# A change to a kernel

A Trainium2 kernel in raw Bass. Each change is traced through the code before it is run; then its result is given, and at the end why.

## The inputs

From the reference program:

~~~python
D_MODEL = 1024
BATCH = 1
SEQ = 512
DEPTH = 2
CTX_LEN = 256
GRID_W = 64
N_MIXERS = 3
EXPAND = 2
D_INNER = EXPAND * D_MODEL
EPS = 1e-6
DIFF_DH = 64
DIFF_VDH = 2 * DIFF_DH
DIFF_HEADS = D_INNER // DIFF_VDH
ATTN_QBLOCK = 128
ROPE_THETA = 10000.0
NA_DH = 64
NA_HEADS = D_INNER // NA_DH
NA_WIN_H = 8
NA_WIN_W = 16
NA_QCB = NA_WIN_W
NA_BAND = 2 * NA_WIN_W
NA_NCB = GRID_W // NA_QCB
MLSTM_HEADS = 4
MLSTM_DH = D_INNER // MLSTM_HEADS
MLSTM_CONV = 4
MLSTM_CONV_PAD = (2, 1)
QKV_BLOCK = 4
QKV_NBLK = D_INNER // QKV_BLOCK
MLSTM_CHUNK = 64
F32 = jnp.float32
CHUNK = 64
N_META = 16
PAD = 2 * CHUNK - N_META
LEAD = PAD + N_META
Q_BLOCK = 128
N_A_LAYERS = DEPTH // 2
N_B_LAYERS = DEPTH - N_A_LAYERS
NEG = -1e30
DN_HEADS = D_MODEL // 128
DN_DK = 128
DN_DV = 128
DN_KW = DN_HEADS * DN_DK
DN_VW = DN_HEADS * DN_DV
CONV_K = 4
MLA_HEADS = D_MODEL // 128
QK_NOPE = 128
QK_ROPE = 64
QK_DIM = QK_NOPE + QK_ROPE
V_HEAD = 128
MLA_VW = MLA_HEADS * V_HEAD
KV_RANK = D_MODEL // 4
def setup_inputs(seed=0):
    out = dict(first_inputs(seed))
    for name, value in second_inputs(seed + 1).items():
        if name != "x":
            out[name + "_2"] = value
    return out
def setup_inputs(seed=0):
    import zlib
    import numpy as np
    out = dict(_drawn_inputs(seed))
    spreads = {}
    factors = {'mod_b': 2.733,
     'norm_g': 8.0,
     'a_qn_g': 8.0,
     'a_kn_g': 8.0,
     'a_lam': 8.0,
     'a_subln_g': 8.0,
     'b_qn_g': 8.0,
     'b_kn_g': 8.0,
     'b_rpb': 8.0,
     'a_norm_2': 6.797,
     'a_o_gain_2': 8.0,
     'kv_norm_2': 8.0,
     'kv_latent_norm_2': 8.0,
     'k_gain_2': 8.0,
     'b_norm_2': 8.0,
     'b_q_latent_norm_2': 8.0,
     'b_q_gain_2': 8.0}
    for name, (base, spread) in spreads.items():
        noise = np.random.default_rng([zlib.crc32(name.encode()), seed]).standard_normal(out[name].shape)
        drawn = base * np.exp(spread * noise) if base else spread * noise
        out[name] = jnp.asarray(drawn.astype(out[name].dtype))
    for name, factor in factors.items():
        out[name] = (out[name] * factor).astype(out[name].dtype)
    return out
~~~

## The kernel

This version passes the check below. Parts that the changes do not touch are left out, as marked.

~~~python
from contextlib import ExitStack
import numpy as np
import concourse.bass as bass
from concourse import mybir
F32 = mybir.dt.float32
BF16 = mybir.dt.bfloat16
ALU = mybir.AluOpType
ACT = mybir.ActivationFunctionType
AX_X = mybir.AxisListType.X
P = 128
D = 1024
KD = D // P
# ... lines 13 to 284 left out
class DiffMixer:
# ... lines 286 to 387 left out
    def tensor(self, pe):
        nc, s = self.nc, self.s
        def project(x, a0, a1):
            b, t = x // NT, x % NT
            if a0 == 0:
                if t == 0:
                    pe.wait_ge(self.w_loaded[b % 2], 16 * (b // 2 + 1))
                if x >= 2:
                    pe.wait_ge(self.evac, x - 1)
            w = s.w[:, b % 2, :].rearrange("p (a n) -> p a n", a=KD)
            for a in range(a0, a1):
                ins = nc.tensor.matmul(s.psP[:, x % 2, :], s.uT[:, a, t * P:(t + 1) * P], w[:, a, :],
                                       start=(a == 0), stop=(a == KD - 1))
            if a1 == KD:
                ins.then_inc(self.done, 1)
# ... lines 403 to 485 left out
        for i, x, y in self.turns():
            if i == 0:
                pe.wait_ge(opening.late_rows, len(opening.late_place))
            if i is not None:
                scores(i)
            if x is not None:
                opening.tensor_before(pe, x)
                project(x, 0, 6)
            if y is not None:
                out_part(y, 0, 6)
            if i is not None:
# ... lines 497 to 499 left out
            if x is not None:
                project(x, 6, KD)
                opening.tensor_after(pe, x)
            if y is not None:
                out_part(y, 6, KD)
            if i is not None:
# ... lines 506 to 513 left out
    def scalar(self, act):
# ... lines 515 to 557 left out
        for i, x, y in self.turns():
# ... lines 559 to 565 left out
            if last is not None:
                squares(last)
            if i is not None:
                exponentials(i)
            if x is not None and x >= 2:
                copy_heads(x - 2)
            if i is not None:
# ... lines 573 to 618 left out
    def vector(self, dve):
# ... lines 620 to 651 left out
        def evacuate(x):
# ... lines 653 to 657 left out
            elif kind == "z":
# ... lines 659 to 714 left out
        for i, x, y in self.turns():
# ... lines 716 to 719 left out
            if i is None:
                opening.late_vector(dve, x)
            last = self.STEPS - 1 if y == 0 else (x - 1 if x else None)
            heads = last is not None and self.step(last)[1] in "kq"
            if i is not None:
# ... lines 725 to 727 left out
            if i is not None:
                weights(i)
            if last is not None:
# ... lines 731 to 1040 left out
class NearMixer:
# ... lines 1042 to 1147 left out
    def load(self, sp, b, n):
# ... lines 1149 to 1152 left out
        elif b:
# ... lines 1154 to 1205 left out
    def tensor(self, pe, order, table_out):
        nc, s, norm, H = self.nc, self.s, self.norm, self.H
        def project(m):
            j, a = divmod(m, 4)
            x, p = j // 7, self.ORDER[j % 7]
            g, kind, pr = self.step(x)
            b, first, _ = self.chunk(x)
            if a == 0:
                if j >= 4:
                    pe.wait_ge(self.parts, self.read(j - 4))
                if first and p in (1, 2, 3):
                    pe.wait_ge(self.w_in_sem[p - 1], 16 * (b + 1))
                if first and p in (6, 7, 4):
                    pe.wait_ge(self.ts, 4 * b + {6: 2, 7: 3, 4: 4}[p])
                if b == 0:
                    if p == 1:
                        pe.wait_ge(norm.dve_done, 2 * pr + 1)
                    elif p == 2:
                        pe.wait_ge(norm.act_done, 2 * pr + 1)
                    elif p in (6, 3, 7):
                        pe.wait_ge(norm.sums, 4 * pr + {6: 2, 3: 3, 7: 4}[p])
                    elif p == 4:
                        pe.wait_ge(norm.act_done, 2 * pr + 2)
            if p in (1, 2, 4, 7):
                k, t = {1: (a, 0), 2: (4 + a, 0), 4: (4 + a, 1), 7: (a, 1)}[p]
                tokens = s.uT[:, k, :].rearrange("p (i t n) -> p i t n", t=2, n=P)[:, :, t, :]
            else:
                tokens = s.us[:, {5: 0, 6: 1, 3: 2}[p], a, :, :]
            if p in (1, 2, 3, 7):
                k, c = {1: (a, 0), 2: (4 + a, 0), 3: (4 + a, 1), 7: (a, 1)}[p]
                w = s.w[:, k, H * c:H * (c + 1)]
            else:
                w = s.wt[:, {5: 0, 6: 1, 4: 2}[p], a, :]
            if kind == "z":
                lhsT, rhs = w[:, pr * P:(pr + 1) * P], tokens[:, 0:2, :]
                out = s.psP[:, j % 4, 0:H].rearrange("p (i n) -> p i n", n=P)
            else:
                lhsT, rhs, out = tokens[:, pr, :], w, s.psP[:, j % 4, 0:H]
            ins = nc.tensor.matmul(out, lhsT, rhs, start=(a == 0), stop=(a == 3))
            if a == 3:
                ins.then_inc(self.done, 1)
# ... lines 1247 to 1261 left out
        def products(m0, m1):
            for m in range(m0, m1):
                if m < self.PRODUCTS:
                    project(m)
# ... lines 1266 to 1438 left out
    def weight_sum(self, dve, b, n):
# ... lines 1440 to 1447 left out
        elif n == 2:
# ... lines 1449 to 1451 left out
        elif n == 3:
# ... lines 1453 to 1472 left out
    def add_part(self, dve, j):
# ... lines 1474 to 1488 left out
        elif p == 2:
            dve.wait_ge(self.parts, n + 1)
            nc.vector.tensor_tensor(c11, part, ps, ALU.add).then_inc(self.parts, 1)
        elif p == 6:
            nc.vector.tensor_tensor(part, part, ps, ALU.add).then_inc(self.parts, 1)
        elif p == 5:
            dve.wait_ge(self.parts, n + 3)
            nc.vector.tensor_tensor(c22, part, ps, ALU.add).then_inc(self.parts, 1)
        elif p == 3:
            dve.wait_ge(self.parts, n + 4)
            nc.vector.tensor_tensor(c12, c22, ps, ALU.add).then_inc(self.parts, 1)
        elif p == 7:
# ... lines 1501 to 1505 left out
    def add_parts(self, dve, i, early):
        for j in (self.early if early else self.late)[i]:
# ... lines 1508 to 1513 left out
            elif first and p in (2, 6):
# ... lines 1515 to 1520 left out
            elif n:
# ... lines 1522 to 1845 left out
                ins = nc.vector.tensor_scalar(s.uT[:, b, chunk_cols(t)], self.place(t, b), self.gcol[:, b:b + 1], None, ALU.mult)
            ve.done(ins, "uT%d" % t)
        normed(0)
        for t in range(1, CH):
            normed(t)
            evacuate(t - 1)
        evacuate(LT)
        dve.wait_ge(te.sem, te.at("taps"))
        ve.done(nc.vector.tensor_copy(s.cw[:, :, :, :].rearrange("p c h k -> p (c h k)"), s.ps[:, 4, 0:96]), "cw")
        dve.wait_ge(self.const_in, 16 * self.N_CONST)
        chain.mark(nc.vector.tensor_scalar(self.gain, self.gain, 0.5, None, ALU.mult))
        chain.mark(nc.vector.tensor_copy(s.neg[:, :], self.neg))
    def gates_T(self, pe):
        nc, s, ac, te = self.nc, self.s, self.ac, self.te
        pe.wait_ge(ac.sem, ac.at("gates"))
        pe.wait_ge(self.ve.sem, self.ve.at("memsets"))
        for t in range(CH):
            ins = nc.tensor.transpose(s.ps[0:chunk_len(t), 7, t * 16:(t + 1) * 16], self.gates[:, chunk_cols(t)],
                                      s.ident[0:16, 0:16])
        te.done(ins, "gates_T")
    def vector_gates(self, dve):
        nc, s, te, ac, ve, row, chain = self.nc, self.s, self.te, self.ac, self.ve, self.row, self.chain
        dve.wait_ge(te.sem, te.at("gates_T"))
        ve.done(nc.vector.tensor_tensor(row(TMP), self.ba_ps[:, 1], self.dtb.unsqueeze(2).to_broadcast([P, NH, CH]), ALU.add), "x")
        dve.wait_ge(ve.sem, ve.at("x"))
        chain.step(nc.vector.tensor_scalar(row(G), row(TMP), -1.0, None, ALU.mult))
        ve.done(nc.vector.tensor_tensor(row(G), row(G), row(TMP), ALU.min), "absx")
        dve.wait_ge(ac.sem, ac.at("exp_alog"))
        ve.done(nc.vector.tensor_scalar(row(G), row(G), 1.0, None, ALU.add), "onep")
        dve.wait_ge(ac.sem, ac.at("ln"))
        chain.step(nc.vector.scalar_tensor_tensor(row(G), row(TMP), 0.0, row(G), ALU.max, ALU.add))
        ve.done(nc.vector.scalar_tensor_tensor(row(G), row(G), -1.0, self.alog.unsqueeze(2).to_broadcast([P, NH, CH]),
                                               ALU.mult, ALU.mult), "gmul")
        dve.wait_ge(ve.sem, ve.at("gmul"))
        ve.done(nc.vector.tensor_scalar(s.sm[:, G, :, 0], s.sm[:, G, :, 0], self.valid, None, ALU.mult), "g")
        ve.done(nc.vector.tensor_scalar(row(BETA), row(BETA), 0.5, 0.5, ALU.mult, ALU.add), "beta")
    def scalar_gates(self, act):
        nc, ve, row = self.nc, self.ve, self.row
        ac = self.ac
        act.wait_ge(ve.sem, ve.at("x"))
        ac.done(nc.scalar.activation(row(BETA), self.ba_ps[:, 0], ACT.Tanh, scale=0.5), "beta_tanh")
        act.wait_ge(ve.sem, ve.at("absx"))
        ac.done(nc.scalar.activation(row(G), row(G), ACT.Exp), "exp_x")
        act.wait_ge(self.const_in, 16 * self.N_CONST)
        ac.done(nc.scalar.activation(self.alog, self.alog, ACT.Exp), "exp_alog")
        act.wait_ge(ve.sem, ve.at("onep"))
        ac.done(nc.scalar.activation(row(G), row(G), ACT.Ln), "ln")
    def gate_sums(self, pe):
        nc, s, ac, ve, te = self.nc, self.s, self.ac, self.ve, self.te
        pe.wait_ge(ve.sem, ve.at("g"))
        g = self.row(G).rearrange("p h t -> p (h t)")
        nc.tensor.matmul(s.ps[:, 6, 0:NH * CH], s.masks[:, 0, :], g, start=True, stop=True)
        te.done(nc.tensor.matmul(s.ps[:, 6, NH * CH:2 * NH * CH], s.masks[:, LEVELS + 1, :], g, start=True, stop=True), "sums")
    def vector_decays(self, dve):
        nc, s, te, ac, ve, row, chain = self.nc, self.s, self.te, self.ac, self.ve, self.row, self.chain
        dve.wait_ge(te.sem, te.at("sums"))
        ve.done(nc.vector.tensor_copy(row(GC), self.sums_ps[:, 0]), "gc")
        dve.wait_ge(ve.sem, ve.at("gc"))
        ve.done(nc.vector.tensor_tensor(row(GL), self.sums_ps[:, 1], row(GC), ALU.subtract), "gdec")
        dve.wait_ge(ac.sem, ac.at("egl"))
        chain.mark(nc.vector.memset(row(QUARTER), 0.25))
        chain.mark(nc.vector.tensor_scalar(row(NBETA), row(BETA), -1.0, None, ALU.mult))
        chain.mark(nc.vector.tensor_scalar(row(NGC), row(GC), -1.0, None, ALU.mult))
        chain.mark(nc.vector.tensor_scalar(row(EG), row(EG), 0.5, None, ALU.mult))
        chain.mark(nc.vector.memset(s.ps[:, 6, 0:2 * CH], 0.0))
        chain.settle()
        ve.done(nc.vector.tensor_scalar(row(EDEC), row(EDEC), 0.5, None, ALU.mult), "facs")
    def scalar_decays(self, act):
        nc, ve, row = self.nc, self.ve, self.row
        ac = self.ac
        act.wait_ge(ve.sem, ve.at("gdec"))
        ac.done(nc.scalar.activation(row(EG), row(GC), ACT.Exp), "eg")
        ac.done(nc.scalar.activation(row(EDEC), row(GL), ACT.Exp), "edec")
        ac.done(nc.scalar.activation(row(EGL), self.sums_ps[:, 1], ACT.Exp), "egl")
    def gates_done(self, pe):
        pe.wait_ge(self.ve.sem, self.ve.at("facs"))
def load_head(sp, dst, w, h, w_in):
    for i in range(4):
        cols = slice((h + i * NH) * P, (h + i * NH + 1) * P)
        sp.dma_start(dst[:, :, i, :], w[:, cols].rearrange("(a p) n -> p a n", p=P)).then_inc(w_in[h % 2], 16)
# ... lines 1926 to 1931 stand in the diff
    def __init__(self, nc, sem, s, a, h2, h3, w_in, prepare):
        self.nc, self.s, self.a, self.h2, self.h3, self.w_in = nc, s, a, h2, h3, w_in
        self.prepare = prepare
        names = ("z", "z_copied", "conv", "conv_tanh", "silu", "gate_tanh", "gated_z")
        (self.z, self.zc, self.cn, self.ct, self.si, self.gt, self.gz) = (sem("dh_" + n) for n in names)
        names = ("squares", "square_sums", "sums_eps", "rstd", "factors", "log_decays", "decays", "kk",
                 "system", "kq", "attention", "keys_T", "keys_scaled", "values_T", "values_scaled", "first_level",
                 "first_inverse_T", "first_inverse", "first_copied")
        (self.sq, self.sm, self.se, self.rs, self.fa, self.gr, self.dm, self.kk, self.lt, self.kq, self.at,
         self.tk, self.kd, self.tv, self.vb, self.b1, self.x1, self.x1T, self.x1c) = (sem("df_" + n) for n in names)
        names = ("level", "bx", "bx_copied", "x", "xT", "x_subtracted", "xT_subtracted", "u0", "u0_scaled", "wT",
                 "wT_copied")
        (self.bt, self.bx, self.bc, self.xx, self.xt, self.xs, self.xts, self.u0, self.u0s, self.wd,
         self.wdc) = (sem("ds_" + n) for n in names)
        names = ("state_products", "u", "outputs", "state", "outputs_copied", "squares", "rstd_order", "rstd", "scaled",
                 "scaled_T", "gated")
        (self.ws, self.us, self.oo, self.st, self.oc, self.os, self.cr, self.cs, self.y, self.yT,
         self.fin) = (sem("dc_" + n) for n in names)
        self.wo_in, self.pm, self.pa, self.stored = (sem("do_" + n) for n in ("w_in", "part", "added", "stored"))
        self.parts = [(n, t, 0, NH - 2) for t in range(1, CH) for n in range(2)]
        self.rest = [(n, 0, 0, NH) for n in range(2)] + [(n, t, NH - 2, NH) for t in range(1, CH) for n in range(2)]
        self.OPEN = 7
        self.begun = [(k, e) for e in range(NH - 1) for k in range(2)] + [(k, NH - 2) for k in range(2, self.OPEN)]
        self.main = slice(N_META, TOK)
        self.first = slice(0, N_META)
    def turns(self):
        return range(-2, NH + 1)
    def heads(self, i):
        return [h if 0 <= h < NH else None for h in (i, i + 1, i + 2, i - 1)]
    def part_at(self, i, g):
        q = {1: 0, 3: 1, 4: 2, 5: 3, 7: 4, 9: 5, 10: 6, 11: 7}
        return q.get(g) if i == NH - 1 else None
    def level(self, g):
        return 2 + g // 2
    def out_bank(self, q):
        k = q - len(self.parts)
        return 4 + q % 3 if k < 0 else k % self.OPEN
    def chunks(self, l):
        return range(int(2 ** (l - 1) >= N_META), CH)
    def place(self, main, first, t):
        ps = self.s.ps
        return ps[0:N_META, first[0], first[1]:first[1] + N_META] if t == 0 else ps[:, main, (t - 1) * P:t * P]
    def sync(self, sp):
        s, w = self.s, self.a["a_w_in_2"][0]
        for h in range(2, NH):
            sp.wait_ge(self.z, 8 * (h - 1))
            load_head(sp, s.w[h % 2], w, h, self.w_in)
        w_out = self.a["a_w_out_2"][0].rearrange("(h p) n -> p h n", p=P)
        for n in range(2):
            sp.wait_ge(self.z, 8 * (NH - 1 + n))
            sp.dma_start(s.wo[n], w_out[:, :, n * BANK:(n + 1) * BANK]).then_inc(self.wo_in, 16)
        for k, (n, t, _, _) in enumerate(self.rest):
            sp.wait_ge(self.pa, len(self.parts) + k + 1)
            cols, r = slice(n * BANK, (n + 1) * BANK), chunk_cols(t)
            sp.dma_start(self.h3[r, cols], s.rows[0:chunk_len(t), t, cols]).then_inc(self.stored, 16)
# ... lines 1987 to 1997 stand in the diff
                    pe.wait_ge(self.zc, 6 * h0 + x0 + 1)
# ... lines 1999 to 2008 stand in the diff
            pe.wait_ge(self.sq, 2 * h + 2)
            if h:
                pe.wait_ge(self.x1c, h)
            if h >= 2:
                pe.wait_ge(self.u0s, h - 1)
            for r in range(2):
                for t in range(CH):
                    ins = nc.tensor.matmul(ps[0:chunk_len(t), 6, r * CH + t:r * CH + t + 1], s.sq[:, r, chunk_cols(t)],
                                           s.masks[:, LEVELS + 1, 0:1], start=True, stop=True)
            ins.then_inc(self.sm, 1)
        def log_decays(h):
            pe.wait_ge(self.se, h + 1)
            for t in range(CH):
                n = chunk_len(t)
                out = self.place(5, (6, P), t)
                nc.tensor.matmul(out, s.ident16[0:n, 0:n], s.neg[0:n, 0:n], start=True, stop=False)
                ins = nc.tensor.matmul(out, s.sm[0:n, G, h, t:t + 1].to_broadcast([n, n]), s.masks[0:n, 0, 0:n],
                                       start=False, stop=True)
            ins.then_inc(self.gr, 1)
        def key_products(h):
            pe.wait_ge(self.dm, h + 1)
            for t in range(CH):
                k = s.ck[:, h % 2, chunk_cols(t)]
                ins = nc.tensor.matmul(self.place(5, (6, P), t), k, k, start=True, stop=True)
            ins.then_inc(self.kk, 1)
        def query_products(h):
            pe.wait_ge(self.lt, h + 1)
            for t in range(CH):
                ins = nc.tensor.matmul(self.place(5, (6, P), t), s.ck[:, h % 2, chunk_cols(t)], s.cq[:, h % 4, chunk_cols(t)],
                                       start=True, stop=True)
            ins.then_inc(self.kq, 1)
        def token_rows(src, done):
            for t in range(CH):
                n = chunk_len(t)
                out = ps[0:N_META, 6, P:2 * P] if t == 0 else ps[:, 5, (t - 1) * P:t * P]
                ins = nc.tensor.transpose(out, src[:, chunk_cols(t)], s.ident[:, :])
            ins.then_inc(done, 1)
        def keys_T(h):
            pe.wait_ge(self.at, h + 1)
            token_rows(s.ck[:, h % 2, :], self.tk)
        def values_T(h):
            pe.wait_ge(self.kd, h + 1)
            pe.wait_ge(self.si, 3 * h + 3)
            token_rows(s.cv[:, h % 2, :], self.tv)
        def first_inverse(h):
            pe.wait_ge(self.vb, h + 1)
            pe.wait_ge(self.x1, h + 1)
            for t in range(CH):
                n = chunk_len(t)
                ins = nc.tensor.transpose(self.place(5, (6, P), t), s.XT[0:n, h % 2, chunk_cols(t)], s.ident[0:n, 0:n])
            ins.then_inc(self.x1T, 1)
        fold = {0: sums, 1: log_decays, 2: key_products, 4: query_products, 6: keys_T, 8: values_T, 10: first_inverse}
        def level_products(h, l):
            pe.wait_ge(self.bt, 6 * h + l - 1)
            if l == 2:
                pe.wait_ge(self.x1c, h + 1)
                if h:
                    pe.wait_ge(self.xts, 6 * h)
            else:
                pe.wait_ge(self.xs, 5 * h + l - 2)
                pe.wait_ge(self.xts, 6 * h + l - 2)
            for t in self.chunks(l):
                n, cols = chunk_len(t), chunk_cols(t)
                ins = nc.tensor.matmul(self.place(0, (3, 0), t), s.BT[0:n, cols], s.X[0:n, h % 2, cols], start=True, stop=True)
            ins.then_inc(self.bx, 1)
        def inverse_products(h, l):
            pe.wait_ge(self.bc, 6 * h + l - 1)
            if l == 2 and h:
                pe.wait_ge(self.wdc, h)
                pe.wait_ge(self.u0s, h)
            def x_product(t):
                n, cols = chunk_len(t), chunk_cols(t)
                return nc.tensor.matmul(self.place(1, (3, 16), t), s.XT[0:n, h % 2, cols], s.BX[0:n, cols],
                                        start=True, stop=True)
            def xT_product(t):
                n, cols = chunk_len(t), chunk_cols(t)
                return nc.tensor.matmul(self.place(2, (3, 32), t), s.BX[0:n, cols], s.XT[0:n, h % 2, cols],
                                        start=True, stop=True)
            if self.chunks(l)[0] == 0:
                x_product(0)
# ... lines 2089 to 2108 left out
                ins = nc.tensor.matmul(ps[:, 1, (t - 1) * P:t * P], s.kbe[:, h % 2, (t - 1) * P:t * P],
                                       s.XT[:, h % 2, chunk_cols(t)], start=True, stop=True)
            ins.then_inc(self.wd, 1)
        def scan(h, kind, t):
            n, j = chunk_len(t), CH * h + t
            rows = slice(0, n)
            if kind == "w":
                pe.wait_ge(self.oc, j)
                if t == 1:
                    pe.wait_ge(self.wdc, h + 1)
                nc.tensor.matmul(ps[:, 7, 0:P], s.wdT[:, (t - 1) * P:t * P], s.state[:, :], start=True, stop=True
                                 ).then_inc(self.ws, 1)
                return
            if t == 0:
                pe.wait_ge(self.u0s, h + 1)
                if h:
                    pe.wait_ge(self.fin, CH * h)
                u = s.u0[0:n, 0:P]
            else:
                pe.wait_ge(self.us, LT * h + t)
                if t >= 2:
                    pe.wait_ge(self.fin, CH * h + t - 1)
                u = s.u[:, t % 2, :]
                nc.tensor.matmul(ps[:, 7, P:2 * P], s.cq[:, h % 4, chunk_cols(t)], s.state[:, :], start=True, stop=True)
            if t < LT:
                nc.tensor.matmul(ps[:, 7, 2 * P:3 * P], s.kd[rows, h % 3, t * P:(t + 1) * P], u, start=True, stop=True)
            nc.tensor.matmul(ps[rows, 7, 0:P], s.attT[rows, h % 3, chunk_cols(t)], u, start=True, stop=True
                             ).then_inc(self.oo, 1)
        def gated_T(h, t):
            n, j = chunk_len(t), CH * h + t
            pe.wait_ge(self.y, j + 1)
            pe.wait_ge(self.oc, CH * h + min(t + 2, CH))
            if t == 4:
                pe.wait_ge(self.fin, j)
            nc.tensor.transpose(ps[:, 7, 3 * P:3 * P + n], s.y[0:n, t % 2, :], s.ident[0:n, 0:n]).then_inc(self.yT, 1)
        def begin_rest(j):
            k, e = self.begun[j]
            n, t, e0, _ = self.rest[k]
            if j == 0:
                pe.wait_ge(self.wdc, NH)
                pe.wait_ge(self.u0s, NH)
                pe.wait_ge(self.bc, 6 * NH)
                pe.wait_ge(self.xts, 6 * NH)
                pe.wait_ge(self.pa, len(self.parts))
            nc.tensor.matmul(ps[0:chunk_len(t), self.out_bank(len(self.parts) + k), :], s.yT[:, e, chunk_cols(t)],
                             s.wo[n][:, e, :], start=(e == e0), stop=False)
        def end_rest(k):
            n, t, e0, e1 = self.rest[k]
            if k >= self.OPEN:
                pe.wait_ge(self.pa, len(self.parts) + k - self.OPEN + 1)
            for e in range(e0 if k >= self.OPEN else e1 - 1, e1):
                ins = nc.tensor.matmul(ps[0:chunk_len(t), self.out_bank(len(self.parts) + k), :], s.yT[:, e, chunk_cols(t)],
                                       s.wo[n][:, e, :], start=(e == e0), stop=(e == e1 - 1))
            ins.then_inc(self.pm, 1)
        def out_products(k, n, t, e0, e1):
            b = self.out_bank(k)
            if k >= 3:
                pe.wait_ge(self.pa, k - 2)
            elif k == 0:
                pe.wait_ge(self.wo_in, 32)
                pe.wait_ge(self.gz, 2 * NH)
            else:
                pe.wait_ge(self.x1c, NH)
            m = chunk_len(t)
            for e in range(e0, e1):
                ins = nc.tensor.matmul(ps[0:m, b, :], s.yT[:, e, chunk_cols(t)], s.wo[n][:, e, :], start=(e == e0),
                                       stop=(e == e1 - 1))
            ins.then_inc(self.pm, 1)
        for i in self.turns():
            hs, hf, hp, hc = self.heads(i)
            for g in range(self.SLOTS):
                if hs is not None:
                    (inverse_products if g % 2 else level_products)(hs, self.level(g))
                if hc is not None:
                    if g in self.GATED_T:
                        gated_T(hc, self.GATED_T[g])
                    if g in self.SCAN:
                        scan(hc, *self.SCAN[g])
                    if hc == NH - 1:
                        for j in range(2 * g, min(2 * g + 2, len(self.begun))):
# ... lines 2189 to 2195 stand in the diff
                    if hp == 0 and self.PIECE[g] == 3:
                        self.prepare.gate_sums(pe)
                q = self.part_at(i, g)
                if q is not None:
                    out_products(q, *self.parts[q])
            if hs is not None:
                solved_products(hs)
        pe.wait_ge(self.fin, CH * NH)
        for k in range(len(self.rest)):
            end_rest(k)
    def scalar(self, act):
        nc, s = self.nc, self.s
        ps = s.ps
        half = TOK // 2
        def copy_piece(h, x):
            i, part = divmod(x, 2)
            act.wait_ge(self.z, 8 * h + x + 1)
            if i < 3:
                if h:
                    act.wait_ge(self.cn, 12 * (h - 1) + 4 * (i + 1))
                nc.scalar.copy(s.zp[:, i, 3 + part * half:3 + (part + 1) * half], ps[:, 4, 0:half]).then_inc(self.zc, 1)
            else:
                if h:
                    act.wait_ge(self.gz, 2 * (h - 1) + part + 1)
                nc.scalar.activation(s.thg[:, part * half:(part + 1) * half], ps[:, 4, 0:half], ACT.Tanh, scale=0.5
                                     ).then_inc(self.gt, 1)
        def tanh(h, i):
            act.wait_ge(self.cn, 12 * h + 4 * (i + 1))
            if 3 * h + i:
                act.wait_ge(self.si, 3 * h + i)
            nc.scalar.activation(s.th[:, :], s.ct[:, (3 * h + i) % 2, :], ACT.Tanh, scale=0.5).then_inc(self.ct, 1)
        def squares(h, r):
            act.wait_ge(self.si, 3 * h + r + 1)
            if h:
                act.wait_ge(self.sm, h)
            x = s.cq[:, h % 4, :] if r == 0 else s.ck[:, h % 2, :]
            nc.scalar.activation(s.sq[:, r, :], x, ACT.Square, scale=0.5).then_inc(self.sq, 1)
        def decays(h):
            act.wait_ge(self.gr, h + 1)
            if h:
                act.wait_ge(self.at, h)
            for t in range(CH):
                n = chunk_len(t)
                ins = nc.scalar.activation(s.dm[0:n, chunk_cols(t)], self.place_of(t), ACT.Exp, bias=s.sm[0:n, NGC, h, t:t + 1])
            ins.then_inc(self.dm, 1)
        def copy_first(h):
            act.wait_ge(self.x1T, h + 1)
            if h >= 2:
                act.wait_ge(self.bx, 6 * (h - 1))
            nc.scalar.copy(s.X[0:N_META, h % 2, self.first], self.place_of(0))
            nc.scalar.copy(s.X[:, h % 2, self.main], ps[:, 5, :]).then_inc(self.x1c, 1)
        def copy_level(h, l):
            act.wait_ge(self.bx, 6 * h + l - 1)
            if 6 * h + l > 2:
                act.wait_ge(self.xt, 6 * h + l - 2)
            if self.chunks(l)[0] == 0:
                nc.scalar.copy(s.BX[0:N_META, self.first], ps[0:N_META, 3, 0:N_META])
            nc.scalar.copy(s.BX[:, self.main], ps[:, 0, :]).then_inc(self.bc, 1)
        def copy_wT(h):
            act.wait_ge(self.wd, h + 1)
            if h:
                act.wait_ge(self.ws, LT * h)
            nc.scalar.copy(s.wdT[:, :], ps[:, 1, :]).then_inc(self.wdc, 1)
        def out_squares(h, t):
            n, j = chunk_len(t), CH * h + t
            act.wait_ge(self.oc, j + 1)
            if j:
                act.wait_ge(self.os, j)
            if j >= 2:
                act.wait_ge(self.cs, j - 1)
            nc.scalar.activation(s.dump[0:n], s.o[0:n, t % 2, :], ACT.Square, scale=s.fac[0:n, h % 4, FS_ROW, t:t + 1],
                                 accum_out=s.tiny[0:n, 64 + j % 2:65 + j % 2]).then_inc(self.os, 1)
        for i in self.turns():
            hs, hf, hp, hc = self.heads(i)
            for g in range(self.SLOTS):
                if hs is not None and g % 2 == 0:
                    copy_level(hs, self.level(g))
                if hc is not None and g in self.SCAN and self.SCAN[g][0] == "o":
                    out_squares(hc, self.SCAN[g][1])
                if hf is not None:
                    if g == 1:
                        decays(hf)
# ... lines 2278 to 2284 stand in the diff
                        if hp == 0 and self.PIECE[g] == 4:
                            self.prepare.scalar_decays(act)
                    if g in (5, 7, 11):
                        tanh(hp, (5, 7, 11).index(g))
                    if g in (8, 9):
                        squares(hp, g - 8)
            if hs is not None:
                copy_wT(hs)
    def place_of(self, t):
        return self.place(5, (6, P), t)
    def gpsimd(self, pool):
        nc, s = self.nc, self.s
        def rstd(h):
            rs = s.tiny[:, 10:20]
            pool.wait_ge(self.se, h + 1)
            if h:
                pool.wait_ge(self.fa, 5 * h)
            nc.gpsimd.tensor_tensor(rs, s.tiny[:, 0:10], s.half[:, :], ALU.pow).then_inc(self.rs, 1)
        def out_rstd(h, t):
            n, j = chunk_len(t), CH * h + t
            x = s.tiny[0:n, 68 + j % 2:69 + j % 2]
            pool.wait_ge(self.os, j + 1)
            if j >= 2:
                pool.wait_ge(self.y, j - 1)
            nc.gpsimd.tensor_tensor(x, s.tiny[0:n, 64 + j % 2:65 + j % 2], s.eps[0:n, 0:1], ALU.add).then_inc(self.cr, 1)
            pool.wait_ge(self.cr, 2 * j + 1)
            nc.gpsimd.tensor_tensor(x, x, s.half[0:n, 0:1], ALU.pow).then_inc(self.cr, 1)
            pool.wait_ge(self.cr, 2 * j + 2)
            nc.gpsimd.tensor_tensor(x, x, s.fac[0:n, h % 4, FQ_ROW, t:t + 1], ALU.mult).then_inc(self.cs, 1)
        for i in self.turns():
            hs, hf, hp, hc = self.heads(i)
            for g in range(self.SLOTS):
                if hc is not None and g in self.SCAN and self.SCAN[g][0] == "o":
                    out_rstd(hc, self.SCAN[g][1])
                if hf is not None and g == 0:
                    rstd(hf)
    def vector(self, dve):
        nc, s = self.nc, self.s
        ps = s.ps
        half = TOK // 2
        main, first = self.main, self.first
        by_chunk = lambda x: x.rearrange("p (t d) -> p t d", d=P)
        mask = lambda l: s.masks[:, l:l + 1, :].to_broadcast([P, LT, P])
        def conv(h, i, k):
            out = s.ct[:, (3 * h + i) % 2, :]
            j = 12 * h + 4 * i + 3 - k
            if k == 3:
                dve.wait_ge(self.zc, 6 * h + 2 * i + 2)
                if 3 * h + i >= 2:
                    dve.wait_ge(self.si, 3 * h + i - 1)
                nc.vector.tensor_scalar(out, s.zp[:, i, 3:3 + TOK], s.cw[:, i, h, 3:4], None, ALU.mult).then_inc(self.cn, 1)
            else:
                dve.wait_ge(self.cn, j)
                nc.vector.scalar_tensor_tensor(out, s.zp[:, i, k:k + TOK], s.cw[:, i, h, k:k + 1], out, ALU.mult,
                                               ALU.add).then_inc(self.cn, 1)
        def silu(h, i):
            out = (s.cq[:, h % 4, :], s.ck[:, h % 2, :], s.cv[:, h % 2, :])[i]
            dve.wait_ge(self.ct, 3 * h + i + 1)
            if i == 0 and h >= 4:
                dve.wait_ge(self.oo, CH * (h - 3))
            if i == 1 and h >= 2:
                dve.wait_ge(self.tk, h - 1)
            if i == 2 and h >= 2:
                dve.wait_ge(self.tv, h - 1)
            nc.vector.scalar_tensor_tensor(out, s.th[:, :], 1.0, s.ct[:, (3 * h + i) % 2, :], ALU.add, ALU.mult
                                           ).then_inc(self.si, 1)
        def gate(h, part):
            dve.wait_ge(self.gt, 2 * h + part + 1)
            cols = slice(part * half, (part + 1) * half)
            nc.vector.scalar_tensor_tensor(s.yT[:, h, cols], s.thg[:, cols], 1.0, ps[:, 4, 0:half], ALU.add, ALU.mult
                                           ).then_inc(self.gz, 1)
        def sums(h):
            dve.wait_ge(self.sm, h + 1)
            if h:
                dve.wait_ge(self.rs, h)
                dve.wait_ge(self.fa, 5 * h)
            nc.vector.tensor_scalar(s.tiny[:, 0:10], ps[:, 6, 0:10], EPS, None, ALU.add).then_inc(self.se, 1)
        def factors(h):
            f = s.fac[:, h % 4, :, :]
            rq, rk, k2 = s.tiny[:, 10:15], s.tiny[:, 15:20], s.tiny[:, 5:10]
            dve.wait_ge(self.rs, h + 1)
            if h >= 4:
                dve.wait_ge(self.y, CH * (h - 3))
                dve.wait_ge(self.cs, CH * (h - 3))
            nc.vector.tensor_tensor(f[:, 0:4, :], s.sm[:, 0:4, h, :], rk.unsqueeze(1).to_broadcast([P, 4, CH]), ALU.mult
# ... lines 2370 to 2387 left out
        def first_level(h):
            dve.wait_ge(self.lt, h + 1)
            nc.vector.tensor_tensor(s.B1[0:N_META, first], s.LT[0:N_META, h % 2, first], s.masks[0:N_META, 1, 0:N_META], ALU.mult)
            nc.vector.tensor_tensor(by_chunk(s.B1[:, main]), by_chunk(s.LT[:, h % 2, main]), mask(1), ALU.mult
                                    ).then_inc(self.b1, 1)
        def first_inverse(h):
            dve.wait_ge(self.b1, h + 1)
# ... lines 2395 to 2490 left out
        for i in self.turns():
            hs, hf, hp, hc = self.heads(i)
            for g in range(self.SLOTS):
                if hp is not None and g == self.SLOTS - 1:
                    gate(hp, 0)
                if hs is not None:
                    if g % 2:
                        inverse(hs, self.level(g))
                    elif g < self.SLOTS - 2:
                        level(hs, self.level(g) + 1)
                if hc is not None:
# ... lines 2502 to 2507 left out
                if hf is not None:
# ... lines 2509 to 2516 left out
                if hp == 0 and g == 3:
                    self.prepare.vector_gates(dve)
                if hp == 0 and g == 7:
                    self.prepare.vector_decays(dve)
                if hp is not None:
                    for at, x in ((4, 0), (6, 1), (10, 2)):
                        if g in (at, at + 1):
                            for k in (3, 2) if g == at else (1, 0):
                                conv(hp, x, k)
                    if g in (6, 8):
                        silu(hp, (g - 6) // 2)
                q = self.part_at(i, g)
                if q is not None:
                    out_add(q, *self.parts[q][0:2])
            if hf is not None:
                level(hf, 2)
            if hs is not None:
# ... lines 2534 to 2536 left out
def delta_layer(nc, sem, s, a, h2, h3, w_in, ahead):
    prepare = DeltaPrepare(nc, sem, s, a, h2, w_in, ahead)
    mixer = DeltaMixer(nc, sem, s, a, h2, h3, w_in, prepare)
    with nc.Block() as block:
        @block.sync
        def _(sp):
            prepare.sync(sp)
            mixer.sync(sp)
        @block.tensor
        def _(pe):
            prepare.tensor(pe)
            mixer.tensor(pe)
        @block.scalar
        def _(act):
            prepare.scalar(act)
            mixer.scalar(act)
        @block.gpsimd
        def _(pool):
            prepare.gpsimd(pool)
            mixer.gpsimd(pool)
        @block.vector
        def _(dve):
            prepare.vector(dve)
# ... lines 2560 to 2628 left out
class LatentMixer:
# ... lines 2630 to 2695 left out
    def gate_products(self, pe, i):
# ... lines 2697 to 2701 left out
        elif i == 6:
            pe.wait_ge(ve.sem, ve.at("qpT%d" % (LT - 1)))
        elif i == 7:
# ... lines 2705 to 3119 left out
class LatentAttention:
# ... lines 3121 to 3153 left out
    def tensor(self, pe):
# ... lines 3155 to 3157 left out
        def scores(u):
            h, t = units[u]
            if self.prior[u] is not None:
# ... lines 3161 to 3192 left out
        def project(i, h):
            n, t = self.out_tiles[i]
            if h == 0:
                if t == 0:
                    pe.wait_ge(self.mixer.wo_in[n], 16)
                if i >= 4:
                    pe.wait_ge(self.added, i - 3)
            if i < 2 and h >= NH - 2:
                pe.wait_ge(self.y_done, h + 1)
            ins = nc.tensor.matmul(s.ps[:, (i + 1) % 4, :], self.yT[:, h, t * P:(t + 1) * P], s.wo[n][:, h, :],
                                   start=(h == 0), stop=(h == NH - 1))
            if h == NH - 1:
                ins.then_inc(self.mm, 1)
# ... lines 3206 to 3217 left out
        for h in range(NH - 1):
            project(0, h)
        for piece in range(4):
            values(NH - 1, piece)
        for h in range(NH - 1):
            project(1, h)
        project(0, NH - 1)
        project(1, NH - 1)
        for i in range(2, len(self.out_tiles)):
            for h in range(NH):
                project(i, h)
# ... lines 3229 to 3346 left out
def program(nc, a, upto=4):
    with ExitStack() as top:
# ... lines 3349 to 3351 left out
        h2 = a.get("h2") or nc.dram_tensor("h2", (N_LAT, D), F32, kind="Internal").ap()
# ... lines 3353 to 3408 left out
~~~

## The check

Each version is built for the chip and then run in the instruction-level simulator with its race detector on. The run must end, and the outputs must be finite and agree with the reference within bounds. A version can fail by a data race, a semaphore race, a deadlock, NaN or inf, wrong values, a read of memory that it has not written, or a refusal by the build. The simulator fills memory that was never written with NaN and refuses most reads of bytes that still belong to an earlier tile. The race detector takes semaphore waits and drains, with what follows from them, as order. Queue order serves between TensorE's matmuls and transposes, except in the row-tile case below; on another engine it does not order a compute instruction's write after an earlier compute instruction's read, whatever the distance. It also counts as data races, when nothing orders them, two engines on one PSUM bank and 32-partition quadrant, reads included; two matmuls from different row tiles of one tiling mode into one bank and quadrant; and two Pool instructions in which different Q7 cores both read or both write the same 16 partitions, the cores being counted from each operand's start partition. A wait on an engine's compute instruction covers its earlier compute instructions. Most reads of SBUF or PSUM bytes last written under another tensor's name are refused, padding included.

## Change 1, to the kernel above

~~~diff
--- before.py
+++ after.py
@@ -1926,6 +1926,7 @@
 class DeltaMixer:
     SLOTS = 2 * (LEVELS - 1)
     PIECE = {1: 0, 3: 1, 4: 2, 5: 3, 7: 4, 9: 5, 10: 6, 11: 7}
+    SPLIT = 7
     SCAN = {0: ("o", 0), 1: ("w", 1), 2: ("o", 1), 3: ("w", 2), 4: ("o", 2), 5: ("w", 3), 6: ("o", 3), 7: ("w", 4),
             8: ("o", 4)}
     GATED_T = {3: 0, 5: 1, 7: 2, 9: 3, 10: 4}
@@ -1987,11 +1988,11 @@
     def tensor(self, pe):
         nc, s = self.nc, self.s
         ps = s.ps
-        def project(h, x):
+        def project(h, x, b0=0, b1=KD):
             i, half = divmod(x, 2)
             if x == 0:
                 pe.wait_ge(self.w_in[h % 2], 64 * (h // 2 + 1))
-            if 8 * h + x:
+            if b0 == 0 and 8 * h + x:
                 before = 8 * h + x - 1
                 h0, x0 = divmod(before, 8)
                 if x0 < 6:
@@ -1999,10 +2000,11 @@
                 else:
                     pe.wait_ge(self.gz, 2 * h0 + x0 - 5)
             n = TOK // 2
-            for b in range(KD):
+            for b in range(b0, b1):
                 ins = nc.tensor.matmul(ps[:, 4, 0:n], s.w[h % 2][:, b, i, :], s.uT[:, b, half * n:(half + 1) * n],
                                        start=(b == 0), stop=(b == KD - 1))
-            ins.then_inc(self.z, 1)
+            if b1 == KD:
+                ins.then_inc(self.z, 1)
         def sums(h):
             if h == 0:
                 self.prepare.gates_done(pe)
@@ -2189,7 +2191,11 @@
                             begin_rest(j)
                 if hf is not None and g in fold:
                     fold[g](hf)
-                if hp is not None and g in self.PIECE:
+                if hp is not None and g == self.SPLIT:
+                    project(hp, self.PIECE[g], 0, KD // 2)
+                elif hp is not None and g == self.SPLIT + 1:
+                    project(hp, self.PIECE[g - 1], KD // 2, KD)
+                elif hp is not None and g in self.PIECE:
                     project(hp, self.PIECE[g])
                     if hp == 0 and self.PIECE[g] == 0:
                         self.prepare.gates_T(pe)
@@ -2278,7 +2284,9 @@
                     if g == 10:
                         copy_first(hf)
                 if hp is not None:
-                    if g in self.PIECE:
+                    if g == self.SPLIT + 1:
+                        copy_piece(hp, self.PIECE[g - 1])
+                    elif g in self.PIECE and g != self.SPLIT:
                         copy_piece(hp, self.PIECE[g])
                         if hp == 0 and self.PIECE[g] == 2:
                             self.prepare.scalar_gates(act)
~~~

### Trace

1. Hunks in order.
 - Class constants: `SPLIT = 7` is added; `PIECE` is unchanged, so `PIECE[7]` is 4 and slot 8 has no piece.
 - `project(h, x, b0=0, b1=KD)`: the wait on the previous piece is taken only if `b0 == 0`. Touches PSUM bank 4, `w_in`, `zc`, `gz`.
 - The matmul loop runs `range(b0, b1)`; `z` is incremented only if `b1 == KD`.
 - Tensor slot loop: slot 7 issues b 0..3 of piece 4, slot 8 issues b 4..7, and other slots go to the old branch, which also holds `gates_T` and `gate_sums`.
 - Scalar slot loop: slot 8 calls `copy_piece(hp, PIECE[7])`; slot 7 is excluded from the old branch, which also holds `scalar_gates` and `scalar_decays`.

2. Range of slots. The counts `6 * h + l - 1` with `level(g) = 2 + g // 2` give six levels for each head, so `SLOTS` is 12 and g runs 0..11. That agrees with `PIECE` keys up to 11. Slot 8 exists in every turn, so the second half is always issued for each hp from 0 to NH-1 (turns i = -2 to NH-3).

3. Is the accumulation group in bank 4 broken between the two halves? At g=7, b=0 carries `start=True`; at g=8, b=7 carries `stop=True`.
 Between them on TensorE come the rest of slot 7 and the start of slot 8. For slot 8 these are `level_products(hs, 6)` (bank 0, or bank 3 for the first chunk), `scan(hc, "o", 4)` (bank 7) and `fold[8]`, which is `values_T` (banks 5 and 6). `out_products` can use bank 4, but `part_at` returns a slot only for i == NH-1, where hp = NH+1 is None. `begin_rest` needs hc == NH-1, so i = NH, also without hp.
 By the Trainium skill's PSUM page, a start flag clears bits only in its own bank and quadrants, so bank 4's partial sum survives. This closes.

4. Who else touches bank 4 while the group is open? The readers are `copy_piece` and the Vector `gate`. For piece 4, the first half waits with before = 8h+3, x0 = 3, so `zc >= 6h+4`: pieces 0 to 3 are copied. The earlier `gate` reads are ordered through earlier pieces. The second half skips the wait but stands behind the first on the same queue. ScalarE reads bank 4 only after `z >= 8h+5`, and that increment is on b=7 in slot 8. TensorE completes matmuls in issue order, so all eight are covered. This closes.

5. Count of `z`. Pieces 0..3 give 8h+4, the first half gives nothing, the second gives 8h+5, piece 5 at g=9 gives 8h+6. The total stays 8 for each head, so the `sync` waits `8 * (h - 1)` are met as before, and the weight slot is not refilled until the whole head has been projected.

6. Does the later copy form a cycle among `project`, `copy_piece` and the convolutions? Piece 5 at g=9 waits `zc >= 6h+5`, supplied by `copy_piece(hp, 4)` at ScalarE slot 8. That copy waits `cn >= 12h`, from the previous head. `tanh(hp, 1)` at ScalarE slot 7 now precedes the copy and waits `cn >= 12h+8`; `conv(hp, 1, ...)` at Vector slots 6 and 7 waits `zc >= 6h+4`, which is pieces 0..3 only. `conv(hp, 2, 3)` at Vector slot 10 waits `zc >= 6h+6`, given by pieces 4 and 5, copied at slots 8 and 9. No cycle comes from the moved copy.
 The PE's slot 8 `values_T(hf)` now stands before the second half. It waits on `kd` and on `si >= 3*hf+3`, where hf is the previous head, so it needs no value of hp's piece 4. This closes on the printed lines.

7. The companions of the branches. On TensorE, `gates_T` hangs on piece 0 (g=1) and `gate_sums` on `PIECE[g] == 3` (g=5). Neither slot is 7 or 8, so both still run.
 On ScalarE, `scalar_gates` hangs on piece 2 (g=4) and still runs. The remaining one is:
 `if hp == 0 and self.PIECE[g] == 4:` / `self.prepare.scalar_decays(act)`.
 It is indented one level below `elif g in self.PIECE and g != self.SPLIT:`. Is there any g for which it is reached? `PIECE[g] == 4` holds only for g = 7. At g=7 the `elif` is false because g == SPLIT. At g=8 the first branch is taken, and it holds only `copy_piece`. So `scalar_decays` is never called.

8. What waits for it? `scalar_decays` makes three marked instructions: "eg", "edec" and "egl". `vector_decays` is still called at `hp == 0 and g == 7` in the Vector loop. It issues "gc", waits, issues "gdec", then runs `dve.wait_ge(ac.sem, ac.at("egl"))`.
 Is `ac.at("egl")` still a positive value that nothing meets? The definition of `ac` is left out. However, `gates_T` calls `ac.at("gates")` in the tensor block, which `delta_layer` builds before the scalar block, so `at` must give positions known in advance rather than counted from `done` calls. The printed `ac.done` calls are "beta_tanh", "exp_x", "exp_alog" and "ln" in `scalar_gates`, then the three missing ones. No printed increment replaces them, so the semaphore stays three short of the needed value.

9. Following the stop. At i = -2, hp is 0. The Vector engine blocks in slot 7. After that, "facs" is never marked.
 `gates_done` on TensorE, reached through `sums(0)` at i = -1, waits `ve.at("facs")` for ever. The Vector engine's own `conv(0, 1, 1)`, which follows `vector_decays` in slot 7, is not issued either, so `cn` stays below 8 and `tanh(0, 1)` on ScalarE blocks in slot 7. ScalarE therefore never reaches `copy_piece(0, 4)` in slot 8, and TensorE stops at piece 5 in slot 9, before even reaching `gates_done`. All three queues are stuck in the first turn.

10. Could wrong data surface first? The rows EG, EDEC and EGL would be read unwritten, but `tensor_scalar(row(EG), ...)` comes after the blocked wait, so no such read is executed. No race is made by the split itself (steps 3 and 4).

11. Weighing. The split accumulation and its counts hold. The dropped call to `scalar_decays` is certain on every schedule and leaves the Vector engine waiting for "egl". The forecast is a hang in the first turn of the delta mixer.

Verdict before the run: it deadlocks (chance of passing: 2 in 100).

### Result

The version deadlocked.

~~~text
DeadlockException: Deadlock detected!
simulate(): machine quiescent with 50 timeline(s) still parked — deadlock:
  core 0 I-16031: parked on SemWait { wait: SyncWait { sync_type: semaphore, id: 119, ant_name: Some("dh_z"), wait_mode: sem_ge_imm, wait_value: Some(8), wait_reg: None }, receive_overhead_ns: 0 }
  core 0 I-16237: parked on SemWait { wait: SyncWait { sync_type: semaphore, id: 120, ant_name: Some("dh_z_copied"), wait_mode: sem_ge_imm, wait_value: Some(5), wait_reg: None }, receive_overhead_ns: 29 }
  core 0 I-18665: parked on SemWait { wait: SyncWait { sync_type: semaphore, id: 121, ant_name: Some("dh_conv"), wait_mode: sem_ge_imm, wait_value: Some(8), wait_reg: None }, receive_overhead_ns: 4 }
[cut]
~~~

## Trying a fix

Step 7 found it: `scalar_decays` is unreachable. The cut message shows step 9's stops: `dh_z_copied` 5 is piece 5, `dh_conv` 8 is `tanh(0, 1)`; `dh_z` 8 is `sync`. The call must precede that slot 7 `tanh`; beside the slot 8 copy it would deadlock too.

~~~diff
--- before.py
+++ after.py
@@ -2291,6 +2291,6 @@
                         if hp == 0 and self.PIECE[g] == 2:
                             self.prepare.scalar_gates(act)
-                        if hp == 0 and self.PIECE[g] == 4:
-                            self.prepare.scalar_decays(act)
+                    if hp == 0 and g == self.SPLIT:
+                        self.prepare.scalar_decays(act)
                     if g in (5, 7, 11):
                         tanh(hp, (5, 7, 11).index(g))
~~~

In slot 7 ScalarE waits for "gdec", which needs only `gate_sums` from slot 5 and earlier work. It then marks "egl", so the Vector engine reaches `conv(0, 1, 1)` and `tanh(0, 1)` can run. The order of marks on `ac` is unchanged, and the decays need nothing of piece 4. The remaining risk is a cycle through left-out Vector lines, now that the copy of piece 4 stands behind `values_T`. Chance of passing: 92 in 100.

The patched version passed the check.

The run confirms that the stop is gone and that the split group and its counts pass; a chip was not tried. The patch cures the fault: "egl" is marked again, at slot 7 ahead of the `tanh`. It adds no wait and keeps the whole split, giving up only the old order of piece 4's copy before the decays. That the call would deadlock at slot 8 rests on the code, since no run tried it.

## Why change 1 failed

A wait whose increment is never issued parks its engine on every schedule; the printed waits and calls decide this. Before the change, slot 7 entered the branch `if g in self.PIECE:`, so the piece's copy and the nested call were issued together, ahead of the slot's `tanh`. A chip would hang too (not run); the Trainium skill's hang page lists unsatisfiable semaphore waits as a cause.

The trace in hindsight. The forecast was right and the cause is the real one. Step 7 decided it, by asking for which g the nested test can hold, and step 9 followed the stop correctly. One detail is false. Step 3: "or bank 3 for the first chunk". At level 6, `chunks` starts at `int(32 >= N_META)` = 1, so only bank 0 is written; the conclusion stands. Step 6 says "This closes on the printed lines", but the increments of `kd` and the third `silu` are left out. Step 8 inferred how `at` counts from left-out code. The pass of the patched version settles the first doubt in the simulator. For the second, the deadlock and that pass together show that the wait for "egl" needed the missing marks; they do not show how `at` counts.

To carry over. When a work item moves to another slot and its old slot is excluded from a branch, list every call nested in that branch, under a test on the same index or not. Check that each is still reachable, and that it is still issued before any wait on its own queue that depends on it through another engine.
